# A change to a kernel

A Trainium2 kernel in raw Bass. Each change is traced through the code before it is run; then its result is given, and at the end why.

## The inputs

From the reference program:

~~~python
D_MODEL = 1024
BATCH = 1
SEQ = 512
DEPTH = 1
NSA_HEADS = 16
NSA_KV_GROUPS = 2
NSA_HEADS_PER_GROUP = NSA_HEADS // NSA_KV_GROUPS
NSA_HEAD_DIM = 64
CMP_BLOCK = 32
CMP_STRIDE = 16
CMP_HIDDEN = 256
SLC_BLOCK = 64
SLC_TOPN = 16
WINDOW = 512
Q_BLOCK = 128
ROPE_THETA = 500000.0
ROPE_DIM = NSA_HEAD_DIM // 4
FORCED_SCORE = 1.0e4
RET_HEADS = 8
RET_KEY_DIM = 64
RET_VAL_DIM = 128
RET_CHUNK = 128
RET_ROPE_THETA = 10000.0
D_FF = 2816
EPS = 1e-6
GN_EPS = 1e-5
NEG_INF = -1e30
NSA_Q_W = NSA_HEADS * NSA_HEAD_DIM
NSA_KV_W = NSA_KV_GROUPS * NSA_HEAD_DIM
NSA_GATE_W = 3 * NSA_HEADS
RET_QK_W = RET_HEADS * RET_KEY_DIM
RET_V_W = RET_HEADS * RET_VAL_DIM
IN_WIDTHS = (NSA_Q_W, NSA_KV_W, NSA_KV_W, NSA_KV_W, NSA_KV_W, NSA_KV_W, NSA_KV_W,
             NSA_GATE_W, RET_QK_W, RET_QK_W, RET_V_W, RET_V_W, 2 * D_MODEL)
D_IN = sum(IN_WIDTHS)
CHUNK = 64
SB_HEADS = 8
SB_HEAD_DIM = 64
SB_WIDTH = SB_HEADS * SB_HEAD_DIM
DA_HEADS = 4
DA_HEAD_DIM = 64
N_SUB = 3
NEG = -1e30
def setup_inputs(seed=0):
    out = dict(first_inputs(seed))
    for name, value in second_inputs(seed + 1).items():
        if name != "x":
            out[name + "_2"] = value
    return out
def setup_inputs(seed=0):
    import zlib
    import numpy as np
    out = dict(_drawn_inputs(seed))
    spreads = {}
    factors = {'ffn1_norm': 5.087,
     'mix_norm': 3.817,
     'cmp_pos_emb': 15.469,
     'ret_gn_gain': 22.806,
     'ffn2_norm': 19.424,
     'final_norm': 7.937,
     'b_ada_2': 3.785,
     'da_lambda_q1_2': 64.0,
     'da_lambda_k1_2': 64.0,
     'da_subln_2': 19.064,
     'norm_pre_2': 4.032,
     'norm_post_2': 4.082,
     'da_lambda_q2_2': 8.0,
     'da_lambda_k2_2': 7.623}
    for name, (base, spread) in spreads.items():
        noise = np.random.default_rng([zlib.crc32(name.encode()), seed]).standard_normal(out[name].shape)
        drawn = base * np.exp(spread * noise) if base else spread * noise
        out[name] = __import__('jax').numpy.asarray(drawn.astype(out[name].dtype))
    for name, factor in factors.items():
        out[name] = (out[name] * factor).astype(out[name].dtype)
    return out
~~~

## The kernel

This version passes the check below. Parts that the changes do not touch are left out, as marked.

~~~python
import math
from contextlib import ExitStack
import numpy as np
import concourse.bass as bass
from concourse import mybir
F32 = mybir.dt.float32
F32R = mybir.dt.float32r
BF16 = mybir.dt.bfloat16
ALU = mybir.AluOpType
ACT = mybir.ActivationFunctionType
AX = mybir.AxisListType
P = 128
T = 512
TB = T // P
D = 1024
KD = D // P
# ... lines 17 to 19 left out
GN_EPS = 1e-5
DH = 64
SCALE = DH ** -0.5
N_CMP = (T - 32) // 16 + 1
UNIT = 1024
RING = 4
LOOKAHEAD = 3
# ... lines 27 to 33 left out
ADA_HALF = ADA_N // 2
ADA_STAGES = ("a.ffn2", "b.ffn1")
DOWN_TILES = (8, 8, KF - 16)
VG_W = 2 * P + 48
# ... lines 38 to 43 stand in the diff
        ("a.ffn1.up", *ffn_up), ("a.ffn1.down", *ffn_down),
        ("a.in.fm", [UNIT] * 4, 5), ("a.in.vg", [2 * VG_W] * 4, 1), ("a.in.vr", [UNIT] * 4, 2),
# ... lines 46 to 49 left out
        ("b.in.fm", [UNIT] * 4, 4), ("b.in.tm", [UNIT] * 4, 2),
# ... lines 51 to 53 left out
    out, unit, off = {}, 0, 0
# ... lines 55 to 63 left out
    def sem(self, name):
        if name not in self.sems:
            self.sems[name] = self.stack.enter_context(self.nc.semaphore(name))
        return self.sems[name]
    def to(self, name, *event, by=1):
        self.count[name] = self.count.get(name, 0) + by
        assert (name, event) not in self.made, (name, event)
        self.made[name, event] = self.count[name]
        return by
    def at(self, name, *event):
        if self.known is None:
            return 1
        return self.known[name, event]
class Kernel:
    def __init__(self, nc, dram, out, known, stack):
        self.nc, self.dram, self.out, self.stack = nc, dram, out, stack
        self.plan, self.n_units, _ = stream_plan()
        self.signals = Signals(nc, stack, known)
        self.sem, self.to, self.at = self.signals.sem, self.signals.to, self.signals.at
        self.met = {}
        self.place_tiles()
    def place(self, offset, *specs):
        got = []
        for name, shape, dtype in specs:
            got.append(self.nc.alloc_sbuf_tensor_at(name, list(shape), dtype, offset=offset))
            offset += int(np.prod(shape[1:])) * (2 if dtype == BF16 else 4)
            offset = (offset + 31) // 32 * 32
        assert offset <= self.nc.sbuf_usable_end, (specs[0][0], offset)
        return got, offset
    def place_tiles(self):
        nc, place = self.nc, self.place
# ... lines 95 to 105 left out
        (self.sq, self.ssq, self.tmp), region = place(
            squares, ("sq", [P, 2, T], F32), ("ssq", [P, T], F32), ("tmp", [P, 4, T], F32))
        (self.y1,), _ = place(start + KD * T * 4, ("y_over_hs", [P, KD, T], F32))
        (self.a_s,), behind = place(region, ("ffn_act", [P, 2, KF, T], F32R))
        (self.masks,), _ = place(behind, ("masks", [P, 2, P], F32))
        (ada_w,), _ = place(behind, ("ada_w", [P, 2, ADA_CHUNK], F32))
        self.ada_w, self.ada_acc = (ada_w[:, 0, :], ada_w[:, 1, :], self.sq[:, 1, :]), (self.rs_in, self.ssq)
        self.ps = self.stack.enter_context(nc.psum_tensor("ps", [P, 8, T], F32))
        self.vec = lambda j: self.vecs[:, j, :]
        self.h_parts = (self.hs[:, 0], self.hs[:, 1])
        self.lam = self.rs_in[:, 0:384].rearrange("p (a n) -> p a n", n=64)
        self.rs, self.eps, self.col_in = self.sq[:, 0, :], self.tiny[:, 14:15], self.coef[:, 6, 0:4]
        (pqr, self.vg, self.gates, self.vr), _ = place(
            region, ("pqr", [P, 20, T], F32), ("vg", [P, TB, 5, DH + 1], F32), ("gates", [P, TB, 54], F32),
            ("vr", [P, TB, D], F32))
# ... lines 121 to 130 stand in the diff
            ("perm_n", [P, P], F32), ("cmp_cos", [P, 32], F32), ("cmp_sin", [P, 32], F32),
            ("cmp_bias", [P, 8, 32], F32), ("cmp_mask", [P, 8, 32], F32))
        (self.kc_raw, self.kc, self.vc, self.pc, self.pct), behind = place(
            after_vg, ("kc_raw", [P, N_CMP], F32), ("kc", [P, N_CMP], F32), ("vc", [P, 2, P], F32),
            ("pc", [P, 8, 32], F32), ("pct", [P, 2 * P], F32))
        (self.cx, self.cxs, self.hid, self.hid_rows), end = place(
# ... lines 137 to 145 left out
        (self.scratch_n,), _ = place(region + 8 * T * 4, ("rope_scratch", [P, T], F32))
        self.scratch_cmp = self.tmp[:, 2, :]
        (self.ret_hi, self.ret_lo, self.att_hi, self.att_lo), _ = place(
            region + 12 * T * 4, ("ret_hi", [P, KD, T], F32R), ("ret_lo", [P, KD, T], F32R),
            ("att_hi", [P, KD, T], F32R), ("att_lo", [P, KD, T], F32R))
        (self.mixed_a, self.mix_parts), _ = place(region, ("mixed_a", [P, KD, T], F32), ("mix_parts", [P, 2, KD, T], F32R))
# ... lines 152 to 156 left out
        (self.sb_work, self.sp_hi, self.sp_lo, self.tri), _ = place(
            parts, ("sb_work", [P, 5 * T // 2], F32), ("sp_hi", [P, 5 * T // 2], F32R),
            ("sp_lo", [P, 5 * T // 2], F32R), ("tri", [P, 2, P], F32R))
        (self.v_slot,), _ = place(squares + 2 * 5 * T // 2 * 4, ("v_slot", [P, 2, TB, P], F32))
# ... lines 161 to 163 left out
        (self.pt_d, self.distance, self.slope, self.mean, self.gained), _ = place(
            parts, ("turned_d", [P, 3 * self.PT_AT + T], F32), ("distance", [P, T], F32R), ("slope", [P, 2, P], F32R),
            ("mean", [P, P], F32), ("gained", [P, T], F32))
        self.slopes = self.p2[:, 17, 0:8]
        (self.da_out,), _ = place(region + 8 * T * 4, ("da_out", [P, 2, 4, T], F32R))
        (self.sb_out,), _ = place(region, ("sb_out", [P, 2, 4, T], F32R))
        (self.mixed_b,), _ = place(behind, ("mixed_b", [P, KD, T], F32))
        (self.y2,), _ = place(region, ("y_over_region", [P, KD, T], F32))
    def meet(self, e):
        n = self.met[e.engine] = self.met.get(e.engine, 0) + 1
        e.drain().then_inc(self.sem("met"), 1)
        e.wait_ge(self.sem("met"), 4 * n)
# ... lines 176 to 188 left out
    def act_split(self, g):
# ... lines 190 to 195 left out
        nc.scalar.activation(self.split[:, s, 0, :], self.raw[:, s, :], ACT.Copy).then_inc(self.sem("unit_hi"), 1)
    def pool_split(self, g):
        if g >= self.n_units:
            return
        nc, s = self.nc, g % RING
        nc.gpsimd.wait_ge(self.sem("unit_hi"), g + 1)
        nc.gpsimd.tensor_tensor(self.split[:, s, 1, :], self.raw[:, s, :], self.split[:, s, 0, :].bitcast(F32),
                                ALU.subtract).then_inc(self.sem("unit_lo"), 1)
    def units(self, name):
        ph = self.plan[name]
        per = len(ph["widths"])
        return [(t, u, ph["unit"] + t * per + u) for t in range(ph["n"]) for u in range(per)]
# ... lines 208 to 221 left out
        nc, sem, to, at = self.nc, self.sem, self.to, self.at
        nc.tensor.wait_ge(sem("ssq"), at("ssq", n, KD - 2))
# ... lines 224 to 228 left out
        nc, sem, to, at = self.nc, self.sem, self.to, self.at
# ... lines 230 to 234 left out
        nc, sem, to, at = self.nc, self.sem, self.to, self.at
# ... lines 236 to 244 left out
        nc, sem, to = self.nc, self.sem, self.to
        nc.scalar.activation(out, square, ACT.Sqrt, bias=self.eps, scale=1.0 / D).then_inc(sem("root"), to("root", n))
# ... lines 247 to 253 left out
        nc, sem, to, at = self.nc, self.sem, self.to, self.at
        column = self.tiny[:, 4:8] if column is None else column
        nc.vector.wait_ge(sem("root"), at("root", n))
        nc.vector.reciprocal(column, self.tiny[:, 0:4]).then_inc(sem("rstd"), to("rstd", n))
        nc.vector.wait_ge(sem("rstd"), at("rstd", n))
# ... lines 259 to 263 left out
        nc, sem, to, at = self.nc, self.sem, self.to, self.at
# ... lines 265 to 273 left out
        nc, sem, to = self.nc, self.sem, self.to
# ... lines 275 to 277 left out
        nc, sem, to, at = self.nc, self.sem, self.to, self.at
# ... lines 279 to 283 left out
        nc, sem, to, at = self.nc, self.sem, self.to, self.at
# ... lines 285 to 291 left out
        nc, sem, to, at = self.nc, self.sem, self.to, self.at
# ... lines 293 to 296 left out
    def dve_two_roots(self, n, after):
        nc, sem, to, at = self.nc, self.sem, self.to, self.at
        mean, inverse, both = (self.tiny[:, k:k + 4] for k in (0, 4, 8))
# ... lines 300 to 310 left out
        nc.vector.reciprocal(second, root).then_inc(sem("rstd"), to("rstd", after))
        nc.vector.wait_ge(sem("rstd"), at("rstd", after))
# ... lines 313 to 323 left out
    def dve_normed_to_hs(self, n, gain, rs, shift=None):
        nc, sem, to, at = self.nc, self.sem, self.to, self.at
        def scale(j):
# ... lines 327 to 338 left out
        nc, sem, to, at = self.nc, self.sem, self.to, self.at
# ... lines 340 to 347 left out
        nc, sem, to, at = self.nc, self.sem, self.to, self.at
# ... lines 349 to 354 left out
        nc, sem, to, at = self.nc, self.sem, self.to, self.at
# ... lines 356 to 375 left out
        nc, sem, to, at = self.nc, self.sem, self.to, self.at
# ... lines 377 to 412 left out
        nc, sem, to, at = self.nc, self.sem, self.to, self.at
# ... lines 414 to 451 left out
        nc, sem, to, at = self.nc, self.sem, self.to, self.at
# ... lines 453 to 501 left out
        self.nc.vector.memset(self.ssq[:, :], 0.0).then_inc(self.sem("ssq"), self.to("ssq", n, -1))
# ... lines 503 to 505 left out
        nc, sem, to, at = self.nc, self.sem, self.to, self.at
# ... lines 507 to 509 left out
        nc.vector.wait_ge(sem("ssq"), at("ssq", n, j - 1))
        nc.vector.tensor_tensor(self.ssq[:, :], self.ssq[:, :], self.sq[:, j % 2, :], ALU.add).then_inc(
            sem("ssq"), to("ssq", n, j))
    def act_square(self, n, j, src):
        nc, sem, to, at = self.nc, self.sem, self.to, self.at
        if j >= 2:
            nc.scalar.wait_ge(sem("ssq"), at("ssq", n, j - 2))
        nc.scalar.activation(self.sq[:, j % 2, :], src, ACT.Square).then_inc(sem("squared"), to("squared", n, j))
    def act_square_residual(self, gain=None):
        def residual(stage, j, bank, g):
# ... lines 520 to 523 left out
            if gain is not None:
                if j >= 2:
                    nc.scalar.wait_ge(sem("ssq_gained"), at("ssq_gained", n, j - 2))
                nc.scalar.activation(self.tmp[:, j % 2, :], self.x[:, j, :], ACT.Square,
                                     scale=gain[:, j:j + 1]).then_inc(sem("squared_gained"), to("squared_gained", n, j))
# ... lines 529 to 539 left out
    def dve_add_residual(self, scale, late=None, gained=False):
# ... lines 541 to 562 left out
    def dve_add_normed(self, n, y, post):
        nc, sem, to, at = self.nc, self.sem, self.to, self.at
        self.dve_rstd(post)
        nc.vector.wait_ge(sem("rstd_rows"), at("rstd_rows", post))
        def scale(j):
# ... lines 568 to 578 left out
        nc, sem, to, at = self.nc, self.sem, self.to, self.at
# ... lines 580 to 583 left out
    def pe_fm_tile(self, g, bank, src, k_from=0, k_n=KD, ready=None):
# ... lines 585 to 591 left out
        nc, sem, to, at = self.nc, self.sem, self.to, self.at
# ... lines 593 to 605 left out
    def act_fm_project(self, name, dst, late=False):
        nc, sem, to, at = self.nc, self.sem, self.to, self.at
        for t, u, g in self.units(name):
# ... lines 609 to 612 left out
            if not late and u % 2 == 0:
                nc.scalar.wait_ge(sem("unit_used"), g + 1)
                nc.scalar.activation(dst[:, 4 * t + u, :], self.ps[:, u, :], ACT.Copy).then_inc(
                    sem("fm_act"), to("fm_act", name, t, u))
    def dve_fm_project(self, name, dst, late=False):
        nc, sem, to, at = self.nc, self.sem, self.to, self.at
# ... lines 619 to 621 left out
        for t, u, g in self.units(name):
            if late:
                nc.vector.wait_ge(sem("unit_used"), g + 1)
                nc.vector.tensor_tensor(dst[:, 4 * t + u, :], self.ps[:, u, :], self.rs_in[:, :], ALU.mult).then_inc(
                    sem("fm_dve"), to("fm_dve", name, t, u))
            elif u % 2 == 1:
                nc.vector.wait_ge(sem("unit_used"), g + 1)
                nc.vector.tensor_copy(dst[:, 4 * t + u, :], self.ps[:, u, :]).then_inc(
                    sem("fm_dve"), to("fm_dve", name, t, u))
    TM_BANK = {("a.in.vg", 0): 4, ("a.in.vr", 0): 0, ("a.in.vr", 1): 4, ("b.in.tm", 0): 4, ("b.in.tm", 1): 0}
    def pe_tm_project(self, name, width):
        nc, sem, to, at = self.nc, self.sem, self.to, self.at
        fm = name[0] + ".in.fm"
        for t, u, g in self.units(name):
            bank = self.TM_BANK[name, t]
            if bank == 0 and u == 0:
                last = self.plan[fm]["n"] - 1
                for v in range(4):
                    e = "fm_dve" if fm == "a.in.fm" or v % 2 == 1 else "fm_act"
                    nc.tensor.wait_ge(sem(e), at(e, fm, last, v))
            if name == "a.in.vr" and t == 1 and u == 0:
                nc.tensor.wait_ge(sem("tm_act"), at("tm_act", "a.in.vg", 0, 2))
                nc.tensor.wait_ge(sem("tm_dve"), at("tm_dve", "a.in.vg", 0, 3))
            nc.tensor.wait_ge(sem("unit_lo"), g + 1)
            for kk in range(2):
                j = 2 * u + kk
                for b in range(TB):
                    mm = self.three_passes(self.ps[:, bank + b, 0:width], slice(kk * width, (kk + 1) * width),
# ... lines 650 to 655 stand in the diff
            self.act_split(g + LOOKAHEAD)
            if u == 3:
                nc.scalar.wait_ge(sem("unit_used"), g + 1)
                for b in (0, 2):
                    for dst, src in copies(b, t, self.ps[:, self.TM_BANK[name, t] + b, :]):
                        if name[0] == "a":
                            i = nc.scalar.activation(dst, src, ACT.Copy, scale=self.col_in[:, b:b + 1])
                        else:
                            i = nc.scalar.activation(dst, src, ACT.Copy)
                    i.then_inc(sem("tm_act"), to("tm_act", name, t, b))
# ... lines 666 to 671 stand in the diff
                    for dst, src in copies(b, t, self.ps[:, self.TM_BANK[name, t] + b, :]):
                        if name[0] == "a":
# ... lines 674 to 676 left out
                    i.then_inc(sem("tm_dve"), to("tm_dve", name, t, b))
# ... lines 678 to 684 left out
    def sp_ada(self, chunk, u):
        nc, sem, at = self.nc, self.sem, self.at
        for j in ADA_TILES[u]:
            tile = chunk * KD + j
            if chunk % ADA_HALF == 0 and j < ADA_SLOTS:
                nc.sync.wait_ge(sem("unit_used"), self.plan[ADA_STAGES[chunk // ADA_HALF] + ".up"]["unit"] + 2)
# ... lines 691 to 695 left out
    def sp_ada_stage(self, name):
        units, chunk0 = self.units(name), ADA_HALF * ADA_STAGES.index(name[:-3])
# ... lines 698 to 703 left out
    def dve_ada(self, pre, t, u):
        nc, sem, to, at = self.nc, self.sem, self.to, self.at
        chunk = ADA_HALF * ADA_STAGES.index(pre) + t - 1
        if u == 3 and 1 < t <= ADA_HALF + 1:
            cols = slice((chunk - 1) * TB, chunk * TB)
            nc.vector.wait_ge(sem("ada_summed"), chunk)
            nc.vector.tensor_tensor(self.mod[:, cols], self.ps[:, 4, 0:TB], self.b_ada[:, cols], ALU.add).then_inc(
# ... lines 711 to 724 left out
        nc, sem = self.nc, self.sem
# ... lines 726 to 735 left out
    def pe_rope(self, tag, x, perm, bank, n=T):
        self.nc.tensor.matmul(self.ps[:, bank, 0:n], perm, x, start=True, stop=True).then_inc(
            self.sem("rope_permuted"), self.to("rope_permuted", *tag))
    def pool_rope(self, tag, x, cos, scratch, n=T):
        self.nc.gpsimd.tensor_tensor(scratch[:, 0:n], x, cos, ALU.mult).then_inc(
            self.sem("rope_cos"), self.to("rope_cos", *tag))
    def dve_rope(self, tag, out, sin, bank, scratch, n=T):
        nc, sem, to, at = self.nc, self.sem, self.to, self.at
        nc.vector.wait_ge(sem("rope_permuted"), at("rope_permuted", *tag))
        nc.vector.wait_ge(sem("rope_cos"), at("rope_cos", *tag))
        nc.vector.tensor_tensor(out, self.ps[:, bank, 0:n], sin, ALU.mult).then_inc(
# ... lines 747 to 857 stand in the diff
            if t > 0:
                nc.tensor.wait_ge(sem("gr_scaled"), at("gr_scaled", t - 1, u))
            nc.tensor.wait_ge(sem("unit_lo"), g + 1)
            self.pe_fm_tile(g, u, self.h_parts).then_inc(sem("unit_used"), 1)
    def act_gate_retention(self):
        nc, sem, to, at = self.nc, self.sem, self.to, self.at
        for t, u, g in self.units("a.in.gr"):
            tile, x = t * 4 + u, self.tmp[:, u, :]
# ... lines 866 to 869 left out
            nc.scalar.activation(self.ret_hi[:, tile, :], x, ACT.Copy).then_inc(sem("ret_hi"), to("ret_hi", t, u))
            nc.scalar.activation(self.att_hi[:, tile, :], self.pq[:, tile, :], ACT.Copy).then_inc(
                sem("att_hi"), to("att_hi", t, u))
    def dve_gate_retention(self):
        nc, sem, to, at = self.nc, self.sem, self.to, self.at
        for t, u, g in self.units("a.in.gr"):
# ... lines 876 to 882 left out
            nc.vector.tensor_tensor(x, x, self.pr[:, tile, :], ALU.mult).then_inc(sem("gr_mul"), to("gr_mul", t, u))
            nc.vector.wait_ge(sem("ret_hi"), at("ret_hi", t, u))
            nc.vector.tensor_tensor(self.ret_lo[:, tile, :], x, self.ret_hi[:, tile, :].bitcast(F32),
                                    ALU.subtract).then_inc(sem("ret_lo"), to("ret_lo", t, u))
# ... lines 887 to 892 left out
    def dve_compress(self):
        nc, sem, to, at = self.nc, self.sem, self.to, self.at
        for kv in range(2):
            for g in range(2):
                rows = slice(64 * g, 64 * g + 64)
                for par in range(2):
                    i = nc.vector.tensor_tensor(
                        self.cx[64 * par:64 * par + 64, kv, :, g * N_CMP:(g + 1) * N_CMP],
# ... lines 901 to 906 stand in the diff
        nc.vector.tensor_tensor(flat(self.cxs[:, 1, :, :, :]), flat(self.cx[:, :, :, :]),
                                flat(self.cxs[:, 0, :, :, :]).bitcast(F32), ALU.subtract).then_inc(
# ... lines 909 to 920 left out
    def pool_compress(self):
        self.nc.gpsimd.wait_ge(self.sem("vc"), self.at("vc", "k"))
        self.pool_rope(("cmp",), self.kc_raw[:, :], self.cmp_cos[:, 0:N_CMP], self.scratch_cmp, n=N_CMP)
    def act_compress(self):
        nc, sem, to, at = self.nc, self.sem, self.to, self.at
        flat = lambda a: a.rearrange("p a b c -> p (a b c)")
        nc.scalar.wait_ge(sem("cx"), at("cx"))
        nc.scalar.activation(flat(self.cxs[:, 0, :, :, :]), flat(self.cx[:, :, :, :]), ACT.Copy).then_inc(
            sem("cx_hi"), to("cx_hi"))
# ... lines 930 to 935 stand in the diff
        nc.scalar.wait_ge(sem("hid_turned"), at("hid_turned"))
        nc.scalar.activation(self.hid[:, :, :, :].rearrange("p a b n -> p (a b n)"), self.ps[:, 2, 0:8 * N_CMP],
                             ACT.Copy).then_inc(sem("hid"), to("hid"))
        nc.scalar.activation(self.gates[:, :, :], self.gates[:, :, :], ACT.Sigmoid)
    def pe_compress(self):
        nc, sem, to, at = self.nc, self.sem, self.to, self.at
        nc.tensor.wait_ge(sem("cx_lo"), at("cx_lo"))
        for t, u, g in self.units("a.cmp"):
            kv, part = u // 4, u % 4
            nc.tensor.wait_ge(sem("unit_lo"), g + 1)
            for jj in range(4):
                j = part * 4 + jj
                mm = self.three_passes(self.ps[0:2 * N_CMP, kv, 0:2 * P], slice(jj * 256, (jj + 1) * 256),
# ... lines 949 to 954 stand in the diff
                c = (2 * kv + hf) * 2 * N_CMP
                mm = nc.tensor.transpose(self.ps[:, 2, c:c + 2 * N_CMP], self.hid_rows[:, kv, hf * P:(hf + 1) * P],
                                         self.ident[0:2 * N_CMP, 0:2 * N_CMP])
        mm.then_inc(sem("hid_turned"), to("hid_turned"))
        nc.tensor.wait_ge(sem("hid"), at("hid"))
        for g in range(2):
# ... lines 961 to 963 left out
            for hf in range(2):
                mm = nc.tensor.matmul(self.ps[0:N_CMP, 5 + g, 0:64], self.hid[:, 1, hf, g * N_CMP:(g + 1) * N_CMP],
# ... lines 966 to 971 stand in the diff
        return self.ps[:, first + off // T, off % T:off % T + n]
    def act_split_q(self, e, src, q_parts, z, scale=1.0):
        nc, sem, to = self.nc, self.sem, self.to
        for r in range(2):
            i = nc.scalar.activation(q_parts[64 * r:64 * r + 64, z, r, :], src[64 * r:64 * r + 64, :], ACT.Copy,
                                     scale=scale)
        i.then_inc(sem("q_hi"), to("q_hi", *e))
    def dve_split_q(self, e, src, q_parts, z, scale=1.0):
        nc, sem, to, at = self.nc, self.sem, self.to, self.at
# ... lines 981 to 987 left out
        nc, sem, to = self.nc, self.sem, self.to
# ... lines 989 to 1006 left out
        nc, sem, at = self.nc, self.sem, self.at
# ... lines 1008 to 1026 left out
        nc, sem, to, at = self.nc, self.sem, self.to, self.at
# ... lines 1028 to 1040 left out
        nc, sem, to, at = self.nc, self.sem, self.to, self.at
        bank = self.pe_turn_bank("t", p, i)
# ... lines 1043 to 1138 left out
    def dve_cmp_gated(self, t):
        nc, sem, to, at = self.nc, self.sem, self.to, self.at
        pc, small = self.pc[:, :, 0:N_CMP], self.cmp_small
# ... lines 1142 to 1365 left out
    def pe_stick_breaking(self):
# ... lines 1367 to 1374 left out
        def times_v(m):
# ... lines 1376 to 1381 left out
            for kb in range(TB):
                off, n = SPANS[kb]
# ... lines 1384 to 1386 left out
        def sums(m):
            nc.tensor.wait_ge(sem("sp_lo"), at("sp_lo", m, 2))
            for a in SPAN_ORDER:
                self.pe_sb_score(m, a, False)
                for b in range(a, TB):
                    off, n = SPANS[b]
# ... lines 1393 to 1441 left out
    def dve_stick_breaking(self):
        nc, sem, to, at = self.nc, self.sem, self.to, self.at
        def add(m):
# ... lines 1445 to 1899 left out
    def dve_start(self):
# ... lines 1901 to 1904 left out
        nc.vector.memset(self.ps[:, 6, :], 0.0).then_inc(sem("ssq"), to("ssq", n, -1))
# ... lines 1906 to 1910 left out
        for j in range(KD - 1):
            nc.vector.wait_ge(sem("squared"), at("squared", n, j))
            nc.vector.wait_ge(sem("ssq"), at("ssq", n, j - 1))
            total = self.ps[:, 6, :]
            nc.vector.tensor_tensor(self.ssq[:, :] if j == KD - 2 else total, self.sq[:, j % 2, :], total,
                                    ALU.add).then_inc(sem("ssq"), to("ssq", n, j))
        nc.vector.wait_ge(sem("ident_landed"), 16)
    def act_tables(self, *tables):
        for dst, name in tables:
            self.nc.scalar.dma_start(dst, self.dram[name]).then_inc(self.sem("tables"), 16)
    def tables_here(self, e, n):
        e.wait_ge(self.sem("tables"), 16 * n)
    TABLES_A, TABLES_SB = 12, 15
    def dve_setup(self):
# ... lines 1925 to 1932 left out
        nc.vector.tensor_reduce(self.tiny[:, 0:2], self.lam[:, 4:6, :], AX.X, ALU.add).then_inc(
# ... lines 1934 to 1937 left out
    def act_setup(self):
        nc, sem, to, at = self.nc, self.sem, self.to, self.at
        nc.scalar.wait_ge(sem("lam"), at("lam", "sums"))
        nc.scalar.activation(self.tiny[:, 2:4], self.tiny[:, 0:2], ACT.Exp).then_inc(sem("lam"), to("lam", "exp"))
    def shift(self, s):
        return self.mod[:, 3 * s * KD:(3 * s + 1) * KD]
    def dve_modulation(self, *stages):
        nc, sem, to, at = self.nc, self.sem, self.to, self.at
        nc.vector.wait_ge(sem("ada_out"), ADA_N if 2 in stages else ADA_HALF)
        for s in stages:
            _, scale, gate = (self.mod[:, (3 * s + j) * KD:(3 * s + j + 1) * KD] for j in range(3))
# ... lines 1949 to 1956 left out
    def tensor(self):
        nc, sem, at = self.nc, self.sem, self.at
        self.pe_ffn("a.ffn1")
# ... lines 1960 to 1969 stand in the diff
        self.meet(nc.tensor)
        self.pe_gate_retention()
# ... lines 1972 to 2000 left out
    def scalar(self):
# ... lines 2002 to 2005 left out
        self.act_fm_project("a.in.fm", self.pqr, late=True)
        self.act_tables((self.cos_r[:, :], "cos_r"), (self.sin_r[:, :], "sin_r"), (self.perm_r[:, :], "perm_r"),
                        (self.cos_n[:, :], "cos_n"), (self.sin_n[:, :], "sin_n"), (self.perm_n[:, :], "perm_n"),
                        (self.cmp_cos[:, :], "cmp_cos"), (self.cmp_sin[:, :], "cmp_sin"),
# ... lines 2010 to 2021 stand in the diff
        self.meet(nc.scalar)
# ... lines 2023 to 2051 left out
    def vector(self):
# ... lines 2053 to 2056 left out
        self.dve_fm_project("a.in.fm", self.pqr, late=True)
        nc.vector.memset(self.vg[:, :, :, DH:DH + 1], 1.0)
        nc.vector.memset(self.vg[:, :, 4, 0:DH], 0.0)
        nc.vector.memset(self.gates[:, :, :], 0.0).then_inc(sem("cleared"), to("cleared", "vg"))
# ... lines 2061 to 2070 stand in the diff
        self.meet(nc.vector)
        self.dve_gate_retention()
# ... lines 2073 to 2075 left out
        self.dve_ffn("a.ffn2", self.dve_add_residual(0.5, gained=True), hook=self.dve_ada)
# ... lines 2077 to 2102 left out
    def pool_stage(self, name):
        for t, u, g in self.units(name):
            self.pool_split(g + LOOKAHEAD)
    def pool_ffn(self, pre):
        self.pool_stage(pre + ".up")
        self.pool_stage(pre + ".down")
    def gpsimd(self):
        nc, sem, at = self.nc, self.sem, self.at
        tile = self.tmp_at
        for g in range(LOOKAHEAD):
            self.pool_split(g)
# ... lines 2114 to 2124 stand in the diff
        self.pool_nsa()
        self.meet(nc.gpsimd)
        self.pool_stage("a.in.gr")
        self.meet(nc.gpsimd)
        self.pool_merge("a.merge", self.mixed_a)
        self.pool_stage("a.out")
# ... lines 2131 to 2169 left out
def shape_constants():
# ... lines 2171 to 2187 left out
    cc, cs, _ = rope_table(DH // 4, 500000.0, ends)
# ... lines 2189 to 2213 left out
def lay_out(a):
    split = np.cumsum([1024, 128, 128, 128, 128, 128, 128, 48, 512, 512, 1024, 1024, 2048])
    q, kc, vc, ks, vs, kw, vw, ga, qr, kr, vr, gr, gm = np.split(a["w_in"][0], split[:-1], axis=1)
    parts = []
    add = lambda x: parts.append(np.ascontiguousarray(x).reshape(-1))
# ... lines 2219 to 2241 left out
    ret = tiles(a["w_branch_ret"][0].reshape(8, P, D)[heads].reshape(D, D))
# ... lines 2243 to 2258 left out
    vecs = [col(a["ffn1_norm"]), col(a["mix_norm"]), a["ret_gn_gain"][0][heads].T, col(a["ffn2_norm"]),
# ... lines 2260 to 2271 left out
def kernel(**inputs):
# ... lines 2273 to 2278 left out
    for _ in range(2):
        nc = bacc.Bacc("TRN2", target_bir_lowering=False, num_devices=1)
        dram = {n[3:]: nc.dram_tensor(n, v.shape, mybir.dt.from_np(v.dtype), kind="ExternalInput").ap()
# ... lines 2282 to 2289 left out
~~~

## The check

Each version is built for the chip and then run in the instruction-level simulator with its race detector on. The run must end, and the outputs must be finite and agree with the reference within bounds. A version can fail by a data race, a semaphore race, a deadlock, NaN or inf, wrong values, a read of memory that it has not written, or a refusal by the build. The simulator fills memory that was never written with NaN and refuses most reads of bytes that still belong to an earlier tile.

## Change 1, to the kernel above

~~~diff
--- before.py
+++ after.py
@@ -38,6 +38,7 @@
 NEG = -1.0e30
 SPANS = {0: (0, T), 1: (T, T - P), 3: (2 * T - P, P), 2: (2 * T, T - 2 * P)}
 SPAN_ORDER = (0, 1, 3, 2)
+RET_SPANS = (SPANS, {2: (5 * T // 2, T - 2 * P), 0: (3 * T, T), 1: (4 * T, T - P), 3: (5 * T - P, P)})
 def stream_plan():
     ffn_up, ffn_down = ([UNIT] * 4, KF // 2), ([w * P for w in DOWN_TILES] * 4, 2)
     plan = [
@@ -121,10 +122,15 @@
         after_vg = region + 20 * T * 4 + TB * (5 * (DH + 1) + 54) * 4 + 32 & ~31
         after_vr = after_vg + TB * D * 4
         self.pqr, self.pq, self.pr = pqr, pqr[:, 0:12, :], pqr[:, 12:20, :]
-        (self.cos_r, self.sin_r, self.perm_r, self.decay, self.sd, self.bn, self.mv), _ = place(
+        (self.cos_r, self.sin_r, self.perm_r, self.decay, self.sd, self.bn, self.mv, o_ret), ret_end = place(
             after_vr, ("cos_r", [P, T], F32), ("sin_r", [P, T], F32), ("perm_r", [P, P], F32),
-            ("decay", [P, 2, T], F32), ("decayed", [P, TB, T], F32), ("bn", [P, TB, 6], F32), ("mv", [P, 2, TB, 2], F32))
+            ("decay", [P, 2, T], F32), ("decayed", [P, 2, 5 * T // 2], F32), ("bn", [P, TB, 6], F32),
+            ("mv", [P, 2, TB, 2], F32), ("o_ret", [P, TB, P], F32))
+        self.o_ret = (o_ret, self.ssq[:, :].rearrange("p (b n) -> p b n", b=TB))
+        self.ret_roped = ((self.tmp[:, 0, :], self.tmp[:, 1, :]), (self.tmp[:, 2, :], self.tmp[:, 3, :]))
+        self.ret_cos = (self.sq[:, 0, :], self.sq[:, 1, :])
         tables = nc.sbuf_usable_end - 8064 & ~31
+        assert ret_end <= tables
         (self.pos, self.w2, self.cos_n, self.sin_n, self.perm_n, self.cmp_cos, self.cmp_sin, self.cmp_bias,
          self.cmp_mask), _ = place(
             tables, ("pos", [P, 2, 16], F32), ("w2", [P, 2, 2, 64], F32), ("cos_n", [P, T], F32), ("sin_n", [P, T], F32),
@@ -650,6 +656,8 @@
                                            self.hs[:, 0, j, b * P:(b + 1) * P], self.hs[:, 1, j, b * P:(b + 1) * P],
                                            g % RING, j == 0, j == KD - 1, weight_moves=True)
             mm.then_inc(sem("unit_used"), 1)
+            if (name, t, u) == ("a.in.vr", 1, 1):
+                self.pe_ret_first_rope()
     def act_tm_project(self, name, copies):
         nc, sem, to, at = self.nc, self.sem, self.to, self.at
         for t, u, g in self.units(name):
@@ -666,6 +674,10 @@
     def dve_tm_project(self, name, copies):
         nc, sem, to, at = self.nc, self.sem, self.to, self.at
         for t, u, g in self.units(name):
+            if (name, t, u) == ("a.in.vr", 1, 3):
+                self.tables_here(nc.vector, self.TABLES_A)
+                for z in range(2):
+                    self.dve_ret_rope(0, z, z)
             if u == 3:
                 nc.vector.wait_ge(sem("unit_used"), g + 1)
                 for b in (1, 3):
@@ -747,111 +759,166 @@
             sem("rope_sin"), to("rope_sin", *tag))
         nc.vector.wait_ge(sem("rope_sin"), at("rope_sin", *tag))
         nc.vector.tensor_tensor(out, out, scratch[:, 0:n], ALU.add).then_inc(sem("roped"), to("roped", *tag))
-    def ret_slots(self):
-        o = [s.rearrange("p (b n) -> p b n", b=TB) for s in (self.tmp[:, 3, :], self.sq[:, 0, :])]
-        return (self.tmp[:, 0, :], self.tmp[:, 1, :]), (self.tmp[:, 2, :], self.sq[:, 1, :]), o
+    def ret_span(self, h, kb):
+        off, n = RET_SPANS[h % 2][kb]
+        return self.ps[:, off // T, off % T:off % T + n]
+    def ret_decayed(self, h, kb):
+        off, n = RET_SPANS[h % 2][kb]
+        off -= 5 * T // 2 * (h % 2)
+        return self.sd[:, h % 2, off:off + n]
+    def pe_ret_rope(self, i, z, bank=7):
+        self.pe_rope(("ret", i, z), self.pr[:, i + 4 * z, :], self.perm_r[:, :], bank)
+    def pe_ret_first_rope(self):
+        nc, sem, at = self.nc, self.sem, self.at
+        self.tables_here(nc.tensor, self.TABLES_A)
+        for b, e in enumerate(("tm_act", "tm_dve")):
+            nc.tensor.wait_ge(sem(e), at(e, "a.in.vr", 0, b + 2))
+        for z in range(2):
+            self.pe_ret_rope(0, z, z)
+    def pe_ret_scores(self, h):
+        nc, sem, to, at = self.nc, self.sem, self.to, self.at
+        q, k = self.ret_roped[h // 2 % 2]
+        rows = slice(64 * (h % 2), 64 * (h % 2) + 64)
+        if h % 2 == 0:
+            nc.tensor.wait_ge(sem("roped"), at("roped", "ret", h // 2, 1))
+        if h == 1:
+            nc.tensor.wait_ge(sem("tm_act"), at("tm_act", "a.in.vr", 1, 0))
+        for kb in SPAN_ORDER:
+            if h > 1:
+                nc.tensor.wait_ge(sem("decayed"), at("decayed", h - 2, kb))
+            if kb == 2 and h > 0:
+                nc.tensor.wait_ge(sem("decayed"), at("decayed", h - 1, 2))
+            nc.tensor.matmul(self.ret_span(h, kb), k[rows, kb * P:(kb + 1) * P], q[rows, kb * P:T],
+                             start=True, stop=True).then_inc(sem("ret_scored"), to("ret_scored", h, kb))
+    def pe_ret_values(self, h):
+        nc, sem, to, at = self.nc, self.sem, self.to, self.at
+        if h == 0:
+            for e in ("tm_act", "tm_dve"):
+                nc.tensor.wait_ge(sem(e), at(e, "a.in.vr", 1, 2 + (e == "tm_dve")))
+        if h > 1:
+            nc.tensor.wait_ge(sem("ret_normed"), at("ret_normed", h - 2))
+        nc.tensor.wait_ge(sem("decayed"), at("decayed", h, 2))
+        for qb in range(TB):
+            for kb in range(qb + 1):
+                mm = nc.tensor.matmul(self.ps[:, 5 + h % 2, qb * P:(qb + 1) * P],
+                                      self.ret_decayed(h, kb)[:, (qb - kb) * P:(qb - kb + 1) * P],
+                                      self.vr[:, kb, h * P:(h + 1) * P], start=kb == 0, stop=kb == qb)
+        mm.then_inc(sem("ret_pv"), to("ret_pv", h))
+    def pe_ret_turn(self, h):
+        nc, sem, to, at = self.nc, self.sem, self.to, self.at
+        nc.tensor.wait_ge(sem("ret_normed"), at("ret_normed", h))
+        for b in range(TB):
+            mm = nc.tensor.transpose(self.ps[:, 7, b * P:(b + 1) * P], self.o_ret[h % 2][:, b, :], self.ident[:, :])
+        mm.then_inc(sem("ret_turned"), to("ret_turned", h))
     def pe_retention(self):
-        nc, sem, to, at = self.nc, self.sem, self.to, self.at
-        (q_slot, k_slot), _, o_slots = self.ret_slots()
-        for i in range(4):
-            if i > 0:
-                nc.tensor.wait_ge(sem("gained"), at("gained", i - 1, 1))
-            self.pe_rope(("ret", i, 0), self.pr[:, i, :], self.perm_r[:, :], 6)
-            self.pe_rope(("ret", i, 1), self.pr[:, i + 4, :], self.perm_r[:, :], 7)
-            nc.tensor.wait_ge(sem("roped"), at("roped", "ret", i, 1))
-            for r in range(2):
-                rows = slice(64 * r, 64 * r + 64)
-                for kb in range(TB):
-                    if r == 1 or i > 0:
-                        nc.tensor.wait_ge(sem("decayed"), at("decayed", i - (r == 0), 1 - r, kb))
-                    nc.tensor.matmul(self.ps[:, kb, 0:T - kb * P], k_slot[rows, kb * P:(kb + 1) * P],
-                                     q_slot[rows, kb * P:T], start=True, stop=True).then_inc(
-                        sem("ret_scored"), to("ret_scored", i, r, kb))
-                if i > 0:
-                    nc.tensor.wait_ge(sem("ret_normed"), at("ret_normed", i - 1, r))
-                for qb in range(TB):
-                    for kb in range(qb + 1):
-                        if qb == kb:
-                            nc.tensor.wait_ge(sem("decayed"), at("decayed", i, r, kb))
-                        mm = nc.tensor.matmul(self.ps[:, 4 + r, qb * P:(qb + 1) * P],
-                                              self.sd[:, kb, (qb - kb) * P:(qb - kb + 1) * P],
-                                              self.vr[:, kb, (2 * i + r) * P:(2 * i + r + 1) * P],
-                                              start=kb == 0, stop=kb == qb)
-                mm.then_inc(sem("ret_pv"), to("ret_pv", i, r))
-            for r in range(2):
-                nc.tensor.wait_ge(sem("ret_normed"), at("ret_normed", i, r))
-                for b in range(TB):
-                    mm = nc.tensor.transpose(self.ps[:, 6 + r, b * P:(b + 1) * P], o_slots[r][:, b, :],
-                                             self.ident[:, :])
-                mm.then_inc(sem("ret_turned"), to("ret_turned", i, r))
+        nc, sem, at = self.nc, self.sem, self.at
+        for h in range(9):
+            i, z = h // 2 + 1, h % 2
+            if h < 8:
+                self.pe_ret_scores(h)
+            if i < 4:
+                if h == 0:
+                    nc.tensor.wait_ge(sem("tm_dve"), at("tm_dve", "a.in.vr", 1, 3))
+                if h in (1, 2):
+                    nc.tensor.wait_ge(sem("rope_sin"), at("rope_sin", "ret", 1, h - 1))
+                if h > 2:
+                    nc.tensor.wait_ge(sem("gained"), at("gained", h - 3))
+                self.pe_ret_rope(i, z)
+            if h > 0:
+                self.pe_ret_values(h - 1)
+            if h > 1:
+                if i < 4:
+                    nc.tensor.wait_ge(sem("rope_sin"), at("rope_sin", "ret", i, z))
+                elif h > 2:
+                    nc.tensor.wait_ge(sem("gained"), at("gained", h - 3))
+                self.pe_ret_turn(h - 2)
+    def pool_ret_cos(self, i, z):
+        nc, sem, at = self.nc, self.sem, self.at
+        if i > 0:
+            nc.gpsimd.wait_ge(sem("roped"), at("roped", "ret", i - 1, z))
+        self.pool_rope(("ret", i, z), self.pr[:, i + 4 * z, :], self.cos_r[:, :], self.ret_cos[z])
+    def pool_ret_first_cos(self):
+        nc, sem, at = self.nc, self.sem, self.at
+        self.tables_here(nc.gpsimd, self.TABLES_A)
+        nc.gpsimd.wait_ge(sem("fm_dve"), at("fm_dve", "a.in.fm", self.plan["a.in.fm"]["n"] - 1, 3))
+        for z in range(2):
+            self.pool_ret_cos(0, z)
     def pool_retention(self):
-        nc, sem, at = self.nc, self.sem, self.at
-        _, scratch, _ = self.ret_slots()
-        for i in range(4):
+        for i in range(1, 4):
             for z in range(2):
-                if i > 0:
-                    nc.gpsimd.wait_ge(sem("roped"), at("roped", "ret", i - 1, z))
-                self.pool_rope(("ret", i, z), self.pr[:, i + 4 * z, :], self.cos_r[:, :], scratch[z])
-    def act_decay(self, i):
-        self.nc.scalar.dma_start(self.decay[:, :, :], self.dram["decay"][2 * i:2 * i + 2].rearrange("h p n -> p h n")
-                                 ).then_inc(self.sem("decay_landed"), 16)
+                self.pool_ret_cos(i, z)
+    def act_decay(self, h):
+        self.nc.scalar.dma_start(self.decay[:, h % 2, :], self.dram["decay"][h]).then_inc(
+            self.sem(f"decay_landed{h % 2}"), 16)
+    def act_ret_gained(self, h):
+        nc, sem, to, at = self.nc, self.sem, self.to, self.at
+        nc.scalar.wait_ge(sem("ret_turned"), at("ret_turned", h))
+        tile = h // 2 + 4 * (h % 2)
+        nc.scalar.activation(self.pr[:, tile, :], self.ps[:, 7, :], ACT.Copy, scale=self.vecs[:, 2, tile:tile + 1]
+                             ).then_inc(sem("gained"), to("gained", h))
     def act_retention(self):
         nc, sem, to, at = self.nc, self.sem, self.to, self.at
-        for i in range(4):
-            if i > 0:
-                nc.scalar.wait_ge(sem("decayed"), at("decayed", i - 1, 1, TB - 1))
-                self.act_decay(i)
-            for r in range(2):
-                nc.scalar.wait_ge(sem("ret_moments"), at("ret_moments", "inverse", i, r))
-                st = self.small[:, 12 * r:12 * r + 12]
-                nc.scalar.activation(st[:, 8:12], st[:, 4:8], ACT.Sqrt).then_inc(sem("ret_rstd"), to("ret_rstd", i, r))
-            for r in range(2):
-                nc.scalar.wait_ge(sem("ret_turned"), at("ret_turned", i, r))
-                nc.scalar.activation(self.pr[:, i + 4 * r, :], self.ps[:, 6 + r, :], ACT.Copy,
-                                     scale=self.vecs[:, 2, i + 4 * r:i + 4 * r + 1]).then_inc(
-                    sem("gained"), to("gained", i, r))
+        for h in range(9):
+            if 1 < h + 1 < 8:
+                nc.scalar.wait_ge(sem("decayed"), at("decayed", h - 1, 2))
+                self.act_decay(h + 1)
+            if h > 0:
+                nc.scalar.wait_ge(sem("ret_moments"), at("ret_moments", "inverse", h - 1))
+                st = self.small[:, 12 * ((h - 1) % 2):12 * ((h - 1) % 2) + 12]
+                nc.scalar.activation(st[:, 8:12], st[:, 4:8], ACT.Sqrt).then_inc(sem("ret_rstd"), to("ret_rstd", h - 1))
+            if h > 1:
+                self.act_ret_gained(h - 2)
+    def dve_ret_decay(self, h):
+        nc, sem, to, at = self.nc, self.sem, self.to, self.at
+        nc.vector.wait_ge(sem(f"decay_landed{h % 2}"), 16 * (h // 2 + 1))
+        if h > 1:
+            nc.vector.wait_ge(sem("ret_pv"), at("ret_pv", h - 2))
+        for kb in SPAN_ORDER:
+            n = T - kb * P
+            if kb != 3:
+                nc.vector.wait_ge(sem("ret_scored"), at("ret_scored", h, 3 if kb == 1 else kb))
+            nc.vector.tensor_tensor(self.ret_decayed(h, kb), self.ret_span(h, kb), self.decay[:, h % 2, 0:n],
+                                    ALU.mult).then_inc(sem("decayed"), to("decayed", h, kb))
+    def dve_ret_moments(self, h):
+        nc, sem, to, at = self.nc, self.sem, self.to, self.at
+        out, st, mv = self.ps[:, 5 + h % 2, :], self.small[:, 12 * (h % 2):12 * (h % 2) + 12], self.mv[:, h % 2]
+        nc.vector.wait_ge(sem("ret_pv"), at("ret_pv", h))
+        for b in range(TB):
+            ins = nc.vector.bn_stats(self.bn[:, b, :], out[:, b * P:(b + 1) * P])
+        ins.then_inc(sem("ret_moments"), to("ret_moments", "stats", h))
+        nc.vector.wait_ge(sem("ret_moments"), at("ret_moments", "stats", h))
+        nc.vector.memset(self.tiny[:, 15:16], 0.0)
+        for b in range(TB):
+            ins = nc.vector.bn_aggr(mv[:, b, :], self.bn[:, b, :])
+        ins.then_inc(sem("ret_moments"), to("ret_moments", "moments", h))
+        nc.vector.wait_ge(sem("ret_moments"), at("ret_moments", "moments", h))
+        nc.vector.tensor_scalar(st[:, 0:4], mv[:, :, 1], GN_EPS, None, ALU.add).then_inc(
+            sem("ret_moments"), to("ret_moments", "var", h))
+        nc.vector.wait_ge(sem("ret_moments"), at("ret_moments", "var", h))
+        nc.vector.reciprocal(st[:, 4:8], st[:, 0:4]).then_inc(sem("ret_moments"), to("ret_moments", "inverse", h))
+    def dve_ret_norm(self, h):
+        nc, sem, to, at = self.nc, self.sem, self.to, self.at
+        nc.vector.wait_ge(sem("ret_rstd"), at("ret_rstd", h))
+        if h > 1:
+            nc.vector.wait_ge(sem("ret_turned"), at("ret_turned", h - 2))
+        for b in range(TB):
+            rstd = 12 * (h % 2) + 8 + b
+            ins = nc.vector.tensor_scalar(self.o_ret[h % 2][:, b, :], self.ps[:, 5 + h % 2, b * P:(b + 1) * P],
+                                          self.mv[:, h % 2, b, 0:1], self.small[:, rstd:rstd + 1],
+                                          ALU.subtract, ALU.mult)
+        ins.then_inc(sem("ret_normed"), to("ret_normed", h))
+    def dve_ret_rope(self, i, z, bank=7):
+        self.dve_rope(("ret", i, z), self.ret_roped[i % 2][z], self.sin_r[:, :], bank, self.ret_cos[z])
     def dve_retention(self):
-        nc, sem, to, at = self.nc, self.sem, self.to, self.at
-        slots, scratch, o_slots = self.ret_slots()
-        for i in range(4):
-            for z in range(2):
-                if i > 0:
-                    nc.vector.wait_ge(sem("ret_scored"), at("ret_scored", i - 1, 1, TB - 1))
-                self.dve_rope(("ret", i, z), slots[z], self.sin_r[:, :], 6 + z, scratch[z])
-            nc.vector.wait_ge(sem("decay_landed"), 16 * (i + 1))
-            for r in range(2):
-                for kb in range(TB):
-                    n = T - kb * P
-                    nc.vector.wait_ge(sem("ret_scored"), at("ret_scored", i, r, kb))
-                    if kb == 0 and (r == 1 or i > 0):
-                        nc.vector.wait_ge(sem("ret_pv"), at("ret_pv", i - (r == 0), 1 - r))
-                    nc.vector.tensor_tensor(self.sd[:, kb, 0:n], self.ps[:, kb, 0:n], self.decay[:, r, 0:n],
-                                            ALU.mult).then_inc(sem("decayed"), to("decayed", i, r, kb))
-            for r in range(2):
-                out, st = self.ps[:, 4 + r, :], self.small[:, 12 * r:12 * r + 12]
-                nc.vector.wait_ge(sem("ret_pv"), at("ret_pv", i, r))
-                for b in range(TB):
-                    ins = nc.vector.bn_stats(self.bn[:, b, :], out[:, b * P:(b + 1) * P])
-                ins.then_inc(sem("ret_moments"), to("ret_moments", "stats", i, r))
-                nc.vector.wait_ge(sem("ret_moments"), at("ret_moments", "stats", i, r))
-                nc.vector.memset(self.tiny[:, 15:16], 0.0)
-                for b in range(TB):
-                    ins = nc.vector.bn_aggr(self.mv[:, r, b, :], self.bn[:, b, :])
-                ins.then_inc(sem("ret_moments"), to("ret_moments", "moments", i, r))
-                nc.vector.wait_ge(sem("ret_moments"), at("ret_moments", "moments", i, r))
-                nc.vector.tensor_scalar(st[:, 0:4], self.mv[:, r, :, 1], GN_EPS, None, ALU.add).then_inc(
-                    sem("ret_moments"), to("ret_moments", "var", i, r))
-                nc.vector.wait_ge(sem("ret_moments"), at("ret_moments", "var", i, r))
-                nc.vector.reciprocal(st[:, 4:8], st[:, 0:4]).then_inc(sem("ret_moments"), to("ret_moments", "inverse", i, r))
-            for r in range(2):
-                nc.vector.wait_ge(sem("ret_rstd"), at("ret_rstd", i, r))
-                if i > 0:
-                    nc.vector.wait_ge(sem("ret_turned"), at("ret_turned", i - 1, r))
-                for b in range(TB):
-                    ins = nc.vector.tensor_scalar(o_slots[r][:, b, :], self.ps[:, 4 + r, b * P:(b + 1) * P],
-                                                  self.mv[:, r, b, 0:1], self.small[:, 12 * r + 8 + b:12 * r + 9 + b],
-                                                  ALU.subtract, ALU.mult)
-                ins.then_inc(sem("ret_normed"), to("ret_normed", i, r))
+        for h in range(9):
+            if h < 8:
+                self.dve_ret_decay(h)
+            if h < 6:
+                self.dve_ret_rope(h // 2 + 1, h % 2)
+            if h > 1:
+                self.dve_ret_norm(h - 2)
+            if h > 0:
+                self.dve_ret_moments(h - 1)
     def pe_gate_retention(self):
         nc, sem, at = self.nc, self.sem, self.at
         for t, u, g in self.units("a.in.gr"):
@@ -901,6 +968,7 @@
                         self.shifted(self.pq[rows, 8 + kv, :], par),
                         self.pos[rows, par, :].unsqueeze(2).to_broadcast([64, 16, N_CMP]), ALU.add)
         i.then_inc(sem("cx"), to("cx"))
+        self.dve_ret_norm(7)
         flat = lambda a: a.rearrange("p a b c -> p (a b c)")
         nc.vector.wait_ge(sem("cx"), at("cx"))
         nc.vector.wait_ge(sem("cx_hi"), at("cx_hi"))
@@ -930,6 +998,7 @@
         for t, u, g in self.units("a.cmp"):
             self.act_split(g + LOOKAHEAD)
         nc.scalar.wait_ge(sem("unit_used"), g + 1)
+        self.act_ret_gained(7)
         for kv in range(2):
             i = nc.scalar.activation(self.hid_rows[:, kv, :], self.ps[0:2 * N_CMP, kv, 0:2 * P], ACT.Gelu_apprx_tanh)
         i.then_inc(sem("hid_rows"), to("hid_rows"))
@@ -949,6 +1018,8 @@
                                        self.cxs[:, 0, kv, j, :], self.cxs[:, 1, kv, j, :], g % RING, j == 0, j == 15,
                                        weight_moves=True)
             mm.then_inc(sem("unit_used"), 1)
+        nc.tensor.wait_ge(sem("gained"), at("gained", 6))
+        self.pe_ret_turn(7)
         nc.tensor.wait_ge(sem("hid_rows"), at("hid_rows"))
         for kv in range(2):
             for hf in range(2):
@@ -966,6 +1037,7 @@
                                       self.w2[:, 1, hf, :], start=hf == 0, stop=hf == 1)
         mm.then_inc(sem("compressed"), to("compressed"))
         nc.tensor.wait_ge(sem("vc"), at("vc", "k"))
+        nc.tensor.wait_ge(sem("gained"), at("gained", 7))
         self.pe_rope(("cmp",), self.kc_raw[:, :], self.perm_n[:, :], 7, n=N_CMP)
     def span(self, first, block):
         off, n = SPANS[block]
@@ -1960,10 +2032,7 @@
         self.pe_fm_project("a.in.fm", "a.in")
         self.pe_tm_project("a.in.vg", VG_W)
         self.pe_tm_project("a.in.vr", 512)
-        self.meet(nc.tensor)
-        self.tables_here(nc.tensor, self.TABLES_A)
         self.pe_retention()
-        self.meet(nc.tensor)
         self.pe_compress()
         self.meet(nc.tensor)
         self.pe_nsa()
@@ -2010,12 +2079,11 @@
                         (self.cmp_bias[:, :, :], "cmp_bias"), (self.cmp_mask[:, :, :], "cmp_mask"),
                         (self.pos[:, :, :], "pos"), (self.w2[:, :, :, :], "cmp_w2"))
         self.act_decay(0)
+        self.act_decay(1)
         nc.scalar.wait_ge(sem("cleared"), at("cleared", "vg"))
         self.act_tm_project("a.in.vg", self.vg_copies)
         self.act_tm_project("a.in.vr", self.vr_copies)
-        self.meet(nc.scalar)
         self.act_retention()
-        self.meet(nc.scalar)
         self.act_compress()
         self.meet(nc.scalar)
         self.act_nsa()
@@ -2061,10 +2129,7 @@
         nc.vector.wait_ge(sem("cleared"), at("cleared", "vg"))
         self.dve_tm_project("a.in.vg", self.vg_copies)
         self.dve_tm_project("a.in.vr", self.vr_copies)
-        self.meet(nc.vector)
-        self.tables_here(nc.vector, self.TABLES_A)
         self.dve_retention()
-        self.meet(nc.vector)
         self.dve_compress()
         self.meet(nc.vector)
         self.dve_nsa()
@@ -2114,11 +2179,11 @@
         self.pool_ffn("a.ffn1")
         self.pool_stage("a.in.fm")
         self.pool_stage("a.in.vg")
-        self.pool_stage("a.in.vr")
-        self.meet(nc.gpsimd)
-        self.tables_here(nc.gpsimd, self.TABLES_A)
+        for t, u, g in self.units("a.in.vr"):
+            self.pool_split(g + LOOKAHEAD)
+            if (t, u) == (1, 0):
+                self.pool_ret_first_cos()
         self.pool_retention()
-        self.meet(nc.gpsimd)
         self.pool_stage("a.cmp")
         self.pool_compress()
         self.meet(nc.gpsimd)
~~~

### Trace

1. Hunks in order.
 - `RET_SPANS`: PSUM spans for even and odd heads.
 - Placement: `decayed` becomes [P,2,1280], and `o_ret`, `ret_roped` (tmp 0-3) and `ret_cos` (sq 0-1) are added with an assert.
 - `pe_tm_project` and `dve_tm_project`: the first rope moves inside `a.in.vr`, banks 0 and 1.
 - Retention is rewritten as a pipeline over heads: bank 7 for rope and turn, 5/6 for values.
 - Compress gains norm, turn and gain of head 7.
 - Two `meet`s go from each of four engines; there are two decay DMAs with a semaphore each.

2. Spans.
 - Even: kb0 0..512 (bank 0), kb1 512..896 and kb3 896..1024 (bank 1), kb2 1024..1280 (bank 2 low).
 - Odd: kb2 1280..1536 (bank 2 high), kb0 bank 3, kb1 2048..2432 and kb3 2432..2560 (bank 4).
 - No span crosses a bank. `ret_decayed` subtracts 1280 for odd heads, giving 0..1280, which fits `sd`.

3. Bank 1 or 4: can PE write kb3 while DVE reads kb1? DVE at kb1 waits `ret_scored(h,3)`, so both are written first. Can PE's h kb1 land while DVE reads (h-2) kb3? PE already passed `decayed(h-1-1,2)` at kb2 of head h-1, and DVE multiplies kb2 last. Closed.

4. Bank 2 is shared by neighbouring heads, with row groups 0-63 and 64-127. Before kb2, PE waits `decayed(h-1,2)`, so the earlier matmul and its read are complete. The PSUM page of the Trainium skill forbids concurrent row tiles in one bank; that wait separates them.

5. First rope. After vr (1,1), PE waits `tm_act(vr,0,2)` and `tm_dve(vr,0,3)`. The copies run in order 0,2 and 1,3, so banks 0-3 are free. Pool computes the cosine products after `fm_dve` of the last tile, which covers all 20 tiles of `pqr`, since `late` puts them all on DVE. PE itself waited on those events at vr (0,0). DVE ropes at (1,3) before its u==3 copies; neither PE nor Pool needs those copies to reach the rope. No cycle.

6. Banks 4-7 hold vr t=1 as b 0-3. Bank 7: h=0 waits `tm_dve(vr,1,3)`. Bank 4: h=1 waits `tm_act(vr,1,0)`. Banks 5 and 6: values(0) waits `tm_act(1,2)` and `tm_dve(1,3)`, which also completes `vr` itself.

7. Bank 7 by hand.
 - h=0: rope(1,0).
 - h=1: wait `rope_sin(1,0)`, rope(1,1).
 - h=2: wait `rope_sin(1,1)`, rope(2,0), wait its `rope_sin`, turn(0).
 - h=3: wait `gained(0)`, rope(2,1), turn(1).
 - h=5: `gained(2)`, rope(3,1), turn(3).
 - h=6: `gained(3)`, turn(4).
 - h=8: `gained(5)`, turn(6).
 - Compress: `gained(6)`, turn(7); the cmp rope waits `gained(7)`.
 Each overwrite has its reader's semaphore.

8. Deadlock, middle trip h=3. PE scores(3) needs `decayed(2,2)`, from DVE trip 2, whose operand scores(2) is already issued. `gained(0)` needs ACT trip 2, which first waits inverse(1): DVE trip 2 after norm(0), with `ret_pv(1)` from PE trip 2. norm(0) needs `ret_rstd(0)` from ACT trip 1. turn(1) needs norm(1), in DVE trip 3 behind rope(2,1), whose permute PE issued before. All point backwards.
 Tail: norm(7) sits after the cx ops and needs `ret_rstd(7)` (ACT trip 8) and `ret_turned(5)`. ACT trip 8 ends on `ret_turned(6)`, which needs norm(6) in DVE trip 8. ACT then issues cx_hi; PE gets cx_lo after norm(7), runs its units and turn(7); ACT gains after `unit_used`. Terminates.

9. Slot reuse.
 - Rope i=2 overwrites tmp 0/1 after `ret_scored(2,2)`, so scores 0 and 1 are done.
 - `sd` waits `ret_pv(h-2)`; `o_ret` waits `ret_turned(h-2)`; values banks wait `ret_normed(h-2)`.
 - `mv` and `small` halves are rewritten by moments(h), which waits `ret_pv(h)`, and PE waits `ret_normed(h-2)` before values(h); for ACT's read of `small` DVE had waited `ret_rstd(h-2)`.
 - `bn` is single, but DVE waits "moments" before going on.
 - `pr[i+4z]` is overwritten by gained only after its rope was used.
 - Pool's sq slot waits `roped(i-1,z)`.

10. Decay DMA: half h%2 gets head h+1 after `decayed(h-1,2)`. Each half has its own semaphore with one DMA in flight, and the wait is 16*(h//2+1). The DMA page of the Trainium skill warns about shared semaphores; here they are separate. The twelve tables share one, but every `TABLES_A` wait is for the full 192.

11. Removed meets: compress overlays. `kc_raw`..`pct` take 128+128+3*1024=3328 B from `after_vg`; that is `vr`. The `cx` placement call's offset is left out. DVE writes `cx` after moments(7), which waited `ret_pv(7)`, so PE no longer reads `vr` or `sd`. `cxs` is written by ACT (first half) and DVE (second half) after `cx`, when cos, sin, perm and decay are dead. Would `cxs` reach `mv`, still read by norm(7)? If `cx` starts at 3328, cx 7936 + cxs 15872 + hid 992 + rows 2048 ends at 30176, while `mv` begins at 16384+18944+96=35424. Clear on that natural reading, but the offset line is unseen.

12. PE compress banks 0-2: cx_lo follows decay(7) on DVE. Banks 5/6 come after `ret_normed(7)`. Tables were awaited by PE, DVE and Pool.

13. Early writers into sq and tmp: does the norm still read them? `rs_in` is read by `fm_dve` late, awaited by Pool, and ACT's squares and DVE's adds of them precede it. Any other reader of `self.rs` lies in left-out lines. `ssq` as `o_ret[1]` is first written at norm(1), after PE finished values(1), so PE's earlier ssq matmul is done.

14. Space: `after_vr` is region + 40960+6064(+pad)+16384, about 63424; new tables are 2048+2048+512+4096+10240+96+64+2048=21152, ending near region+84576. `ffn_act` alone needs 90112 and `ada_w` more behind it, but ADA_CHUNK is unseen. The bound region+84576 <= end-8064 needs 92640 B; a 512-wide `ada_w` already needs 94208. It fits on that width, which its third slot `sq[:, 1, :]` suggests.

15. Operands: Pool touches only SBUF; matmuls stay within a bank; remaining meets are equal on four engines.

16. Forecast: no fault established. The riskiest access is ACT writing `cxs` beside DVE's norm(7) reading `mv`; the byte sum in step 11 separates them, given the natural offset. A pass is expected.

Verdict before the run: it passes the check (chance of passing: 82 in 100).

### Result

The version passed the check. It also gave the right result on a Trainium2 chip.

## Why change 1 passed

A near version failed with a data race:

~~~text
PsumBankConflict: PSUM bank conflict (core 0): DVE READ(ps) and the earlier PE WRITE(ps) both use PSUM bank 7, partitions 0-31, and nothing orders them: the earlier instruction is PE instruction #2382 and engine DVE is only synchronized with PE instructions through #2377.
Prior Instruction I-3891 :  PE Matmult out=[dt.float32@ps_set+3584:[[4096, 128], [1, 512]]] in=[dt.float32@pqr_74_set+8704:[[10240, 128], [1, 512]], dt.float32@perm_r_80_set:[[128, 128], [1, 128]]] start_tensor_calc=True stop_tensor_calc=True tile_size=(128, 128) tile_position=(0, 0)  update:S[rope_permuted]++1
[cut]
~~~

From that version to this one:

~~~diff
--- before.py
+++ after.py
@@ -820,4 +820,6 @@
                 if h == 0:
                     nc.tensor.wait_ge(sem("tm_dve"), at("tm_dve", "a.in.vr", 1, 3))
+                if h in (1, 2):
+                    nc.tensor.wait_ge(sem("rope_sin"), at("rope_sin", "ret", 1, h - 1))
                 if h > 2:
                     nc.tensor.wait_ge(sem("gained"), at("gained", h - 3))
@@ -858,5 +860,5 @@
         nc, sem, to, at = self.nc, self.sem, self.to, self.at
         for h in range(9):
-            if 1 < h + 1 < 7:
+            if 1 < h + 1 < 8:
                 nc.scalar.wait_ge(sem("decayed"), at("decayed", h - 1, 2))
                 self.act_decay(h + 1)
~~~

The place that could most easily have broken is PSUM bank 7, which every later rope permutation and every turn shares. In trip 0 PE issues `pe_ret_rope(1, 0)`. In trip 1 it scores head 1 and writes `pe_ret_rope(1, 1)` into the same bank. The DVE read of the first permutation comes in `dve_rope`, and `rope_permuted` only tells DVE that the data are there. What holds PE back is `nc.tensor.wait_ge(sem("rope_sin"), at("rope_sin", "ret", 1, h - 1))` under `if h in (1, 2):`.

The near version lacks those lines. It also ends the decay loop at `if 1 < h + 1 < 7:`, so `act_decay(7)` is never issued and DVE's wait for 64 on `decay_landed1` would stay at 48; that is a second fault, which the message does not report. The message names PE #2382 writing `ps_set+3584`, which is 7 × 512, so bank 7. The operand `pqr_74_set+8704` is 17 × 512, so `pqr` tile 17, or `pr` tile 5: i=1, z=1. DVE knows PE only through #2377. Four score matmuls lie between the two ropes, so #2377 is likely the rope of (1, 0) and the reader likely its sine multiply.

From h=3, `gained(h - 3)` takes over, and each turn waits for the current `rope_sin` or for an earlier `gained`. The h=2 wait repeats an order that is already there, since `pe_ret_scores(2)` waits for `roped` of (1, 1) before that rope. The deciding rule comes from the message: two engines on one bank and partitions must be ordered. The PSUM page of the Trainium skill says the chip raises an error there instead of stalling.

The trace in hindsight. Step 7 decided it: it lists `rope_sin(1,0)` before rope(1,1) and `rope_sin(1,1)` before rope(2,0); the absence of the first is what the near version's message reports. Recounted, one step has a false index: step 10 puts head h+1 in half h%2, but `act_decay(h + 1)` fills half (h+1)%2, the half that head h-1 used, which is why its wait on `decayed(h-1,2)` is the right one.

Step 16 ranked `cxs` beside `mv` as riskiest, while the near version broke in bank 7. Step 11 assumed the left-out offset of `cx`. Step 13 left open other readers of `self.rs`. Step 14 guessed `ADA_CHUNK` as 512. The passing run reports no race, stale read or refusal there, though it does not print those lines; the chip run shows only that the output was right.

To carry over. When a pipelined rewrite gives several producers one PSUM bank, list every write of that bank in issue order and find, for each, the wait on the previous contents' reader, the first trips included.
